# A change to a kernel

A Trainium2 kernel in Tile. Each change is traced through the code before it is run; then its result is given, and at the end why.

## The inputs

From the reference program:

~~~python
D_MODEL = 1024
BATCH = 1
SEQ = 512
DEPTH = 2
HEAD_DIM = 64
SWA_HEADS = 6
SWA_KV_HEADS = 2
SWA_GROUP = SWA_HEADS // SWA_KV_HEADS
SWA_WINDOW = 128
DIL_WINDOWS = (128, 512, 2048)
DIL_RATES = (1, 4, 16)
DIL_GROUPS = 3
DIL_HEADS_PER_GROUP = 2
DIL_HEADS = DIL_GROUPS * DIL_HEADS_PER_GROUP
MEM_HEADS = 4
MEM_LEN = 256
N_BUCKETS = 32
MAX_DISTANCE = 2048
SELF_HEADS = SWA_HEADS + DIL_HEADS
FFN_DIM = 2816
BLOCK = 128
N_BRANCH = 3
N_SANDWICH = 6
EPS = 1e-6
A_Q = SWA_HEADS * HEAD_DIM
A_KV = SWA_KV_HEADS * HEAD_DIM
B_W = DIL_HEADS * HEAD_DIM
C_W = MEM_HEADS * HEAD_DIM
P_IN = A_Q + 2 * A_KV + 3 * B_W + C_W
kernel_name = "hybrid_swa_dilated_memory_macaron_block"
_drawn_inputs = setup_inputs
def setup_inputs(seed: int = 0) -> dict:
    key = jax.random.key(seed)
    ks = jax.random.split(key, 20)
    f32 = jnp.float32
    def nrm(k, shape, fan_in):
        return jax.random.normal(k, shape, f32) * (fan_in ** -0.5)
    return {
        "x": jax.random.normal(ks[0], (BATCH, SEQ, D_MODEL), f32),
        "mem": jax.random.normal(ks[1], (BATCH, MEM_LEN, D_MODEL), f32),
        "rel_bias": 0.5 * jax.random.normal(ks[2], (N_BUCKETS, SELF_HEADS), f32),
        "norm_gain": 1.0 + 0.05 * jax.random.normal(ks[3], (DEPTH, N_SANDWICH, D_MODEL), f32),
        "mem_norm_gain": 1.0 + 0.05 * jax.random.normal(ks[4], (DEPTH, D_MODEL), f32),
        "w_ffn1_in": nrm(ks[5], (DEPTH, D_MODEL, 2 * FFN_DIM), D_MODEL),
        "w_ffn1_out": nrm(ks[6], (DEPTH, FFN_DIM, D_MODEL), FFN_DIM),
        "w_in": nrm(ks[7], (DEPTH, D_MODEL, P_IN), D_MODEL),
        "sinks": 0.5 * jax.random.normal(ks[8], (DEPTH, SWA_HEADS), f32),
        "w_mem_kv": nrm(ks[9], (DEPTH, D_MODEL, 2 * C_W), D_MODEL),
        "w_gate": nrm(ks[10], (DEPTH, D_MODEL, N_BRANCH * D_MODEL), D_MODEL),
        "b_gate": 0.01 * jax.random.normal(ks[11], (DEPTH, N_BRANCH, D_MODEL), f32),
        "w_br_a": nrm(ks[12], (DEPTH, A_Q, D_MODEL), A_Q),
        "w_br_b": nrm(ks[13], (DEPTH, B_W, D_MODEL), B_W),
        "w_br_c": nrm(ks[14], (DEPTH, C_W, D_MODEL), C_W),
        "w_o": nrm(ks[15], (DEPTH, D_MODEL, D_MODEL), D_MODEL),
        "w_ffn2_in": nrm(ks[16], (DEPTH, D_MODEL, 2 * FFN_DIM), D_MODEL),
        "w_ffn2_out": nrm(ks[17], (DEPTH, FFN_DIM, D_MODEL), FFN_DIM),
    }
def setup_inputs(seed=0):
    import zlib
    import numpy as np
    out = dict(_drawn_inputs(seed))
    spreads = {}
    factors = {'sinks': 5.46, 'b_gate': 8.0}
    for name, (base, spread) in spreads.items():
        noise = np.random.default_rng([zlib.crc32(name.encode()), seed]).standard_normal(out[name].shape)
        drawn = base * np.exp(spread * noise) if base else spread * noise
        out[name] = __import__('jax').numpy.asarray(drawn.astype(out[name].dtype))
    for name, factor in factors.items():
        out[name] = (out[name] * factor).astype(out[name].dtype)
    return out
~~~

## The kernel

This version passes the check below. Parts that the changes do not touch are left out, as marked.

~~~python
from contextlib import ExitStack, contextmanager
import concourse.bass as bass
import concourse.tile as tile
from concourse import mybir
from concourse._compat import with_exitstack
F32 = mybir.dt.float32
F32R = mybir.dt.float32r
AF = mybir.ActivationFunctionType
ALU = mybir.AluOpType
PSUM = bass.MemoryType.PSUM
P = 128
S = 512
HF = 256
KD = 8
DEPTH = 2
EPS = 1e-6
N_BIG, N_RAW, N_WH, N_WL = 53, 4, 5, 5
AHEAD = 400
NEG = -1e30
CHUNKS = ((0, 8), (8, 8), (16, 6))
C_ID, C_J, C_Z1, C_Z2, C_M1, C_M2, C_N = 0, 128, 256, 388, 528, 532, 536
NA, NB1, NB2 = 383, 255, 63
O_A, O_B0, O_B1, O_B2 = 0, 383, 766, 1021
N_OH = 1084
@with_exitstack
def trunk(ctx, tc, xT, memT, rel, gains, mgains, sinks, bgate, w1i, w1o, wz, wkv, wg, wbr, wo, w2i, w2o,
          cst, oneh, out):
    nc = tc.nc
    def pool(name, bufs, space=None):
        kw = {"space": space} if space is not None else {}
        return ctx.enter_context(tc.tile_pool(name=name, bufs=bufs, **kw))
    const = pool("const", 1)
    xpool = pool("xpool", 1)
    big = pool("big", N_BIG)
    raw = pool("raw", N_RAW)
    whp = pool("whp", N_WH)
    wlp = pool("wlp", N_WL)
    scr = pool("scr", 16)
    sml = pool("sml", 4)
    mmp = pool("mmp", 4, PSUM)
    scp = pool("scp", 2, PSUM)
    ptp = pool("ptp", 1, PSUM)
    op = pool("op", 1, PSUM)
    dram = pool("dram", 1, bass.MemoryType.DRAM)
    def bank(pool_, name):
        return pool_.tile([P, 512], F32, tag="b", name=name)
    @contextmanager
    def prio(delta):
        at = tc.cur_priority
        tc.cur_priority = max(0, at + delta)
        yield
        tc.cur_priority = at
    cs = const.tile([P, C_N], F32, name="cs")
    nc.gpsimd.dma_start(cs, cst)
    ident = cs[:, C_ID:C_ID + P]
    ones = const.tile([P, 1], F32, name="ones")
    nc.vector.memset(ones, 1.0)
    mhalf = const.tile([P, 8], F32, name="mhalf")
    nc.vector.memset(mhalf, -0.5)
    gt = const.tile([P, DEPTH * 6 * KD], F32, name="gt")
    nc.gpsimd.dma_start(gt, gains)
    mg = const.tile([P, DEPTH * KD], F32, name="mg")
    nc.gpsimd.dma_start(mg, mgains)
    bg = const.tile([P, DEPTH * 24], F32, name="bg")
    nc.gpsimd.dma_start(bg, bgate)
    sk = const.tile([P, DEPTH * 6], F32, name="sk")
    nc.gpsimd.dma_start(sk, bass.AP(tensor=sinks.tensor, offset=sinks.offset, ap=[[0, P], [1, DEPTH * 6]]))
    X = []
    for f in range(KD):
        t = xpool.tile([P, S], F32, tag=f"x{f}", name=f"x{f}")
        nc.sync.dma_start(t[:, :HF], xT[f * P:(f + 1) * P, :HF])
        X.append(t)
    with prio(AHEAD):
        for f in range(KD):
            nc.gpsimd.dma_start(X[f][:, HF:], xT[f * P:(f + 1) * P, HF:])
    nc.vector.tensor_scalar(bg, bg, 0.5, None, op0=ALU.mult)
    for l in range(DEPTH):
        for n in (1, 5):
            c = (l * 6 + n) * KD
            nc.vector.tensor_scalar(gt[:, c:c + KD], gt[:, c:c + KD], 0.5, None, op0=ALU.mult)
    def gcol(l, n, f):
        c = (l * 6 + n) * KD + f
        return gt[:, c:c + 1]
    def load(units, inter=False):
        kt, n = units[0][0].shape[1:]
        step = 1024 // n
        spans = [(k0, min(step, kt - k0)) for k0 in range(0, kt, step)]
        res = [[] for _ in units]
        order = [(u, sp) for sp in spans for u in range(len(units))] if inter else \
            [(u, sp) for u in range(len(units)) for sp in spans]
        with prio(-AHEAD):
            for u, (k0, kk) in order:
                src, nm = units[u]
                c = kk * n
                r = raw.tile([P, 1024], F32, tag="raw", name=f"raw_{nm}_{k0}")
                h = whp.tile([P, 1024], F32R, tag="wh", name=f"wh_{nm}_{k0}")
                lo = wlp.tile([P, 1024], F32R, tag="wl", name=f"wl_{nm}_{k0}")
                nc.sync.dma_start(r[:, :c].rearrange("p (k n) -> p k n", n=n), src[:, k0:k0 + kk])
                nc.scalar.copy(h[:, :c], r[:, :c])
                nc.vector.tensor_tensor(lo[:, :c], r[:, :c], h[:, :c].bitcast(F32), op=ALU.subtract)
                for k in range(kk):
                    res[u].append((h[:, k * n:(k + 1) * n], lo[:, k * n:(k + 1) * n]))
        return res
    def split(src, nm, scale=None):
        h = big.tile([P, S], F32R, tag="b", name="h_" + nm)
        lo = big.tile([P, S], F32R, tag="b", name="l_" + nm)
        if scale is None:
            nc.scalar.copy(h, src)
            nc.vector.tensor_tensor(lo, src, h.bitcast(F32), op=ALU.subtract)
        else:
            nc.scalar.activation(h, src, AF.Copy, scale=scale)
            nc.vector.scalar_tensor_tensor(lo, src, scale, h.bitcast(F32), op0=ALU.mult, op1=ALU.subtract)
        return h, lo
    def mm3(dst, w, wc, x, tok, first, last):
        wh, wl = w
        xh, xl = x
        nc.tensor.matmul(dst, wh[:, wc], xh[:, tok], start=first, stop=False)
        nc.tensor.matmul(dst, wh[:, wc], xl[:, tok], start=False, stop=False)
        nc.tensor.matmul(dst, wl[:, wc], xh[:, tok], start=False, stop=last)
    ALL = slice(0, S)
    HALVES = (slice(0, HF), slice(HF, S))
    def cols(j):
        return slice(j * P, (j + 1) * P)
    def group(specs, xs, tok, kouter, nm):
        n = tok.stop - tok.start
        per = 512 // n
        res = []
        for i in range(len(specs)):
            if i % per == 0:
                b = bank(mmp, f"{nm}{i}")
            res.append(b[:, i % per * n:(i % per + 1) * n])
        K = len(xs)
        if kouter:
            order = [(k, i) for k in range(K) for i in range(len(specs))]
        else:
            order = [(k, i) for i in range(len(specs)) for k in range(K)]
        for k, i in order:
            w, j = specs[i]
            mm3(res[i], w[k], cols(j), xs[k], tok, k == 0 and (not kouter or i % per == 0),
                k == K - 1 and (not kouter or i % per == per - 1))
        return res
    def rstd_cols(accs, n, nm):
        c = n // P
        st = bank(ptp, "st_" + nm)
        for i in range(c):
            for j, a in enumerate(accs):
                nc.tensor.matmul(st[:, i:i + 1], a[:, i * P:(i + 1) * P], ones, start=j == 0,
                                 stop=j == len(accs) - 1)
        v = sml.tile([P, 4], F32, tag="var", name="var_" + nm)
        nc.vector.tensor_scalar(v[:, :c], st[:, :c], 1.0 / (KD * P), EPS, op0=ALU.mult, op1=ALU.add)
        r = sml.tile([P, 4], F32, tag="rstd", name="rstd_" + nm)
        nc.gpsimd.tensor_tensor(r[:, :c], v[:, :c], mhalf[:, :c], op=ALU.pow)
        return r
    def rows(colv, c, nm):
        b = bank(scp, "row_" + nm)
        for i in range(c):
            nc.tensor.matmul(b[:, i * P:(i + 1) * P], colv[:, i:i + 1].to_broadcast([P, P]), ident,
                             start=True, stop=True)
        return b
    def square(src, nm):
        q = scr.tile([P, HF], F32, tag="s", name="sq_" + nm)
        nc.scalar.activation(q, src, AF.Square)
        return q
    def sumsq(acc, src, nm):
        q = square(src, nm)
        if acc is not None:
            nc.gpsimd.tensor_tensor(q, acc, q, op=ALU.add)
        return q
    class Hs:
        pass
    def new_h(nm):
        h = Hs()
        h.t = [(big.tile([P, S], F32R, tag="b", name=f"hh{k}_{nm}"),
                big.tile([P, S], F32R, tag="b", name=f"hl{k}_{nm}")) for k in range(KD)]
        h.R = big.tile([P, S], F32, tag="b", name="R_" + nm)
        return h
    def pre_tile(h, f, tok, l, n):
        hh, hl = h.t[f]
        g = gcol(l, n, f)
        nc.scalar.activation(hh[:, tok], X[f][:, tok], AF.Copy, scale=g)
        nc.vector.scalar_tensor_tensor(hl[:, tok], X[f][:, tok], g, hh[:, tok].bitcast(F32),
                                       op0=ALU.mult, op1=ALU.subtract)
    def pre_stat(h, tok, nm):
        acc = None
        for f in range(KD):
            acc = sumsq(acc, X[f][:, tok], nm)
        b = rows(rstd_cols([acc], HF, nm), 2, nm)
        nc.scalar.copy(h.R[:, tok], b[:, :HF])
    def post_tile(Y, b, f, tok, l, n):
        t = scr.tile([P, HF], F32, tag="s", name="upd")
        nc.vector.scalar_tensor_tensor(t, Y[f][:, tok], gcol(l, n, f), b[:, :HF], op0=ALU.mult, op1=ALU.mult)
        nc.vector.tensor_tensor(X[f][:, tok], X[f][:, tok], t, op=ALU.add)
    def tail(Y, accs, specs, xs, l, n, nxt, nm, finish):
        h = new_h(nm) if nxt is not None else None
        stats = []
        for i, tok in enumerate(HALVES):
            got = group(specs, xs, tok, True, f"y{i}_{nm}")
            acc, rest = accs[i], []
            for j, p in enumerate(got):
                finish(4 + j, tok, p)
                if j < 2:
                    acc = sumsq(acc, Y[4 + j][:, tok], nm)
                else:
                    rest.append(square(Y[4 + j][:, tok], nm))
            stats.append([acc] + rest)
        for i, tok in enumerate(HALVES):
            b = rows(rstd_cols(stats[i], HF, f"p{i}{nm}"), 2, f"p{i}{nm}")
            for f in range(KD):
                post_tile(Y, b, f, tok, l, n)
                if nxt is not None:
                    pre_tile(h, f, tok, nxt[0], nxt[1])
                else:
                    nc.sync.dma_start(out[f * P:(f + 1) * P, tok], X[f][:, tok])
            if nxt is not None:
                pre_stat(h, tok, f"q{i}{nm}")
        return h
    def ffn(l, h, wi, wout, n_post, nxt, nm):
        Y = [None] * KD
        accs = None
        for ci, (c0, cn) in enumerate(CHUNKS):
            U = []
            for g in range(c0 // 2, (c0 + cn) // 2):
                first = g == 0
                wa, wb = load([(wi[l, g, 0], f"a{g}{nm}"), (wi[l, g, 1], f"b{g}{nm}")], first)
                xs = h.t
                specs = [(wa, 0), (wa, 1), (wb, 0), (wb, 1)]
                uu = [big.tile([P, S], F32, tag="b", name=f"u{g}{j}{nm}") for j in range(2)]
                for tok in (HALVES if first else (ALL,)):
                    n = tok.stop - tok.start
                    got = group(specs, xs, tok, first, f"ab{g}{nm}")
                    for j in range(2):
                        pa, pb = got[j], got[2 + j]
                        s = big.tile([P, S], F32, tag="b", name="s")
                        nc.vector.tensor_tensor(s[:, :n], pa, h.R[:, tok], op=ALU.mult)
                        nc.scalar.activation(s[:, :n], s[:, :n], AF.Silu)
                        nc.gpsimd.tensor_tensor(s[:, :n], s[:, :n], h.R[:, tok], op=ALU.mult)
                        nc.vector.tensor_tensor(uu[j][:, tok], pb, s[:, :n], op=ALU.mult)
                for j in range(2):
                    U.append(split(uu[j], f"u{g}{j}{nm}"))
            lastc = ci == len(CHUNKS) - 1
            def finish(f, tok, p, ci=ci):
                if ci == 0:
                    if Y[f] is None:
                        Y[f] = big.tile([P, S], F32, tag="b", name=f"y{f}{nm}")
                    nc.scalar.copy(Y[f][:, tok], p)
                else:
                    nc.vector.tensor_tensor(Y[f][:, tok], Y[f][:, tok], p, op=ALU.add)
            for fg in range(2):
                w = load([(wout[l, fg, :, c0:c0 + cn, :], f"o{ci}{fg}{nm}")])[0]
                specs = [(w, j) for j in range(4)]
                if lastc and fg == 1:
                    h = tail(Y, accs, specs, U, l, n_post, nxt, nm, finish)
                else:
                    got = group(specs, U, ALL, fg == 0, f"y{ci}{fg}{nm}")
                    for j, p in enumerate(got):
                        finish(4 * fg + j, ALL, p)
                    if lastc:
                        accs = [None, None]
                        for f in range(4):
                            for i, tok in enumerate(HALVES):
                                accs[i] = sumsq(accs[i], Y[f][:, tok], nm)
        return h
    h = new_h("s")
    for tok in HALVES:
        for f in range(KD):
            pre_tile(h, f, tok, 0, 0)
        pre_stat(h, tok, f"s{tok.start}")
    Rm = const.tile([P, HF], F32, name="Rm")
    rm = const.tile([P, 2], F32, name="rm")
    def mem_tile(f, nm):
        t = scr.tile([P, HF], F32, tag="s", name=f"mem{f}{nm}")
        nc.sync.dma_start(t, memT[f * P:(f + 1) * P, :])
        return t
    def mem_norm():
        acc = None
        for f in range(KD):
            acc = sumsq(acc, mem_tile(f, "n"), "m")
        r = rstd_cols([acc], HF, "m")
        nc.vector.tensor_copy(rm, r[:, :2])
        b = rows(r, 2, "m")
        nc.scalar.copy(Rm, b[:, :HF])
    def memory(l):
        hs = []
        for f in range(KD):
            m = mem_tile(f, f"l{l}")
            t = big.tile([P, 2, HF], F32R, tag="b", name=f"mh{f}{l}")
            g = mg[:, l * KD + f:l * KD + f + 1]
            nc.scalar.activation(t[:, 0], m, AF.Copy, scale=g)
            nc.vector.scalar_tensor_tensor(t[:, 1], m, g, t[:, 0].bitcast(F32), op0=ALU.mult, op1=ALU.subtract)
            hs.append((t[:, 0], t[:, 1]))
        kc = big.tile([P, 2, HF], F32, tag="b", name=f"kc{l}")
        vc = big.tile([P, 2, HF], F32, tag="b", name=f"vc{l}")
        w = load([(wkv[l, 0], f"kc{l}")])[0]
        got = group([(w, 0), (w, 1)], hs, slice(0, HF), False, f"kc{l}")
        for j in range(2):
            nc.vector.tensor_tensor(kc[:, j], got[j], Rm, op=ALU.mult)
        w = load([(wkv[l, 1], f"vc{l}")])[0]
        b = bank(mmp, f"vc{l}")
        for j in range(2):
            p = b[:, j * HF:(j + 1) * HF]
            for k in range(KD):
                mm3(p, hs[k], cols(j), w[k], slice(0, HF), k == 0, k == KD - 1)
            nc.scalar.activation(vc[:, j], p, AF.Copy, scale=rm[:, j:j + 1])
        return kc, vc
    bt = dram.tile([5, P, S], F32, name="bt")
    def tables():
        tb = scr.tile([33, 12], F32, tag="tb", name="tb", bufs=1)
        nc.vector.memset(tb, 1.0)
        nc.gpsimd.dma_start(tb[:32], rel)
        vec = dram.tile([12, 384], F32, name="vec")
        for i, (o, n, h0, nh) in enumerate(((O_A, NA, 0, 6), (O_B0, NA, 6, 2), (O_B1, NB1, 8, 2),
                                            (O_B2, NB2, 10, 2))):
            oh = big.tile([P, S], F32, tag="b", name=f"oh{i}")
            nc.gpsimd.dma_start(oh[:33, :n], oneh[:, o:o + n])
            p = bank(scp, f"vec{i}")
            nc.tensor.matmul(p[:nh, :n], tb[:, h0:h0 + nh], oh[:33, :n], start=True, stop=True)
            v = big.tile([P, S], F32, tag="b", name=f"vec{i}")
            nc.vector.tensor_copy(v[:nh, :n], p[:nh, :n])
            nc.gpsimd.dma_start(vec[h0:h0 + nh, :n], v[:nh, :n])
        for hd in range(12):
            w = 256 if hd < 8 else P
            bf = big.tile([P, S], F32, tag="b", name=f"bf{hd}")
            if hd < 10:
                src = bass.AP(tensor=vec.tensor, offset=vec.offset + hd * 384, ap=[[1, P], [1, w]])
                nc.gpsimd.dma_start(bf[:, :w], src)
            else:
                nc.vector.memset(bf[:, :w], NEG)
                src = bass.AP(tensor=vec.tensor, offset=vec.offset + hd * 384, ap=[[1, 32], [1, 32]])
                for q in range(4):
                    nc.gpsimd.dma_start(bf[32 * q:32 * q + 32, 32 * (3 - q):32 * (4 - q)], src)
            p = bank(scp, f"b{hd}")
            nc.tensor.matmul(p[:, :w], cs[:, C_J:C_J + P], bf[:, :w], start=True, stop=True)
            t = scr.tile([P, 256], F32, tag="s", name=f"bias{hd}")
            nc.scalar.copy(t[:, :w], p[:, :w])
            pair, at = (hd % 3, hd // 3 * 256) if hd < 6 else (3, (hd - 6) * 256) if hd < 8 else (4, (hd - 8) * P)
            nc.gpsimd.dma_start(bt[pair, :, at:at + w], t[:, :w])
    def mix(l, h, nm):
        Z = {}
        KC, VC = memory(l)
        BT = []
        for i in range(5):
            t = big.tile([P, S], F32, tag="b", name=f"bias{i}{nm}")
            nc.sync.dma_start(t, bt[i])
            BT.append(t)
        def z_out(names, got, tok):
            n = tok.stop - tok.start
            for nme, p in zip(names, got):
                kind = nme[0]
                rate = {"qb1": 4, "kb1": 4, "vb1": 4, "qb2": 16, "kb2": 16, "vb2": 16}.get(nme, 1)
                if nme not in Z:
                    Z[nme] = big.tile([P, S], F32, tag="b", name=f"{nme}{nm}")
# ... lines 352 to 360 left out
        def z_group(units, halves):
            names = [n for _, ns in units for n in ns]
            w = load([(wz[l, u], f"z{u}{nm}") for u, _ in units], halves)
            specs = [(x, j) for x in w for j in range(2)]
            for tok in (HALVES if halves else (ALL,)):
                got = group(specs, h.t, tok, halves, f"z{units[0][0]}{nm}")
                z_out(names, got, tok)
        def token_major(nme):
            p = bank(ptp, "vt" + nme)
            for i in range(4):
                nc.tensor.transpose(p[:, cols(i)], Z[nme][:, cols(i)], ident)
            v = big.tile([P, S], F32, tag="b", name=f"V{nme}{nm}")
            nc.scalar.copy(v, p)
            return v
        def soft(nblk, src, bias, scol, name):
            mx = sml.tile([P, 4], F32, tag="mx", name="mx" + name, bufs=6)
            for i, (sp, w) in enumerate(src):
                if bias is not None:
                    s = scr.tile([P, 256], F32, tag="s", name="s" + name)
# ... lines 380 to 385 left out
            nm_ = sml.tile([P, 4], F32, tag="nm", name="nm" + name, bufs=6)
# ... lines 387 to 391 left out
        def exps(src, nm_, name):
            d = sml.tile([P, 4], F32, tag="d", name="d" + name, bufs=6)
            res = []
            for i, (sp, w) in enumerate(src):
                e = scr.tile([P, 256], F32, tag="s", name="e" + name)
                nc.scalar.activation(e[:, :w], sp, AF.Exp, bias=nm_[:, i:i + 1], accum_out=d[:, i:i + 1])
                res.append((e[:, :w], w))
            return res, d
        def transposed(pt, name):
            pieces = [e[:, c:c + P] for e, w in pt for c in range(0, w, P)]
            res = []
            for b0 in range(0, len(pieces), 4):
                n = min(4, len(pieces) - b0)
                b = bank(ptp, f"pt{b0}{name}")
                for i in range(n):
                    nc.tensor.transpose(b[:, cols(i)], pieces[b0 + i], ident)
                t = big.tile([P, S], F32, tag="b", name=f"pt{name}")
                nc.scalar.copy(t[:, :n * P], b[:, :n * P])
                res += [t[:, cols(i)] for i in range(n)]
            return res
        def banded(qt, kt, g, name):
            q, k = qt[64 * g:64 * g + 64], kt[64 * g:64 * g + 64]
            b0, b1 = bank(scp, "sa" + name), bank(scp, "sb" + name)
            src = []
            for b, bk, o in ((0, b0, 0), (1, b0, P), (2, b1, 0), (3, b1, 256)):
                k0 = max(b - 1, 0) * P
                w = (b + 1) * P - k0
                nc.tensor.matmul(bk[:, o:o + w], q[:, cols(b)], k[:, k0:k0 + w], start=True, stop=True)
                src.append((bk[:, o:o + w], w))
            return src
        def own(qt, kt, g, name):
            q, k = qt[64 * g:64 * g + 64], kt[64 * g:64 * g + 64]
            b0 = bank(scp, "so" + name)
            src = []
            for b in range(4):
                nc.tensor.matmul(b0[:, cols(b)], q[:, cols(b)], k[:, cols(b)], start=True, stop=True)
                src.append((b0[:, cols(b)], P))
            return src
        def norm_p(pt, rd):
            for i, (e, w) in enumerate(pt):
                nc.gpsimd.tensor_scalar(e, e, rd[:, i:i + 1], 1.0, op0=ALU.mult, op1=ALU.mult)
        def pv(o, g, V, vcol, T, kind):
            i = 0
            for b in range(4):
                ks = [b] if kind == "own" else ([0] if b == 0 else [b - 1, b]) if kind == "band" else [0, 1]
                for j, kb in enumerate(ks):
                    lhs = V[:, kb * P + vcol:kb * P + vcol + 64] if kind != "mem" else V[:, kb, vcol:vcol + 64]
                    nc.tensor.matmul(o[64 * g:64 * g + 64, cols(b)], lhs, T[i], start=(j == 0),
                                     stop=(j == len(ks) - 1))
                    i += 1
        OT = {}
        def attend_mem():
            for j in range(2):
                o = bank(op, f"om{j}{nm}")
                for g in range(2):
# ... lines 447 to 457 left out
                    rd = sml.tile([P, 4], F32, tag="rd", name="rd" + name, bufs=6)
# ... lines 459 to 462 left out
        def attend_swa(va):
            for j in range(3):
                o = bank(op, f"oa{j}{nm}")
                for g in range(2):
# ... lines 467 to 472 left out
                    es = sml.tile([P, 4], F32, tag="es", name="es" + name)
                    nc.scalar.activation(es, nm_, AF.Exp, bias=scol)
                    nc.vector.tensor_tensor(d, d, es, op=ALU.add)
                    rd = sml.tile([P, 4], F32, tag="rd", name="rd" + name, bufs=6)
# ... lines 477 to 480 left out
        def attend_dil(V):
            st = sml.tile([P, 3, 4, 2, 2], F32, tag="st", name="st" + nm, bufs=1)
            os_ = []
            for gi in range(3):
# ... lines 485 to 496 left out
                t = big.tile([P, S], F32, tag="b", name=f"ob{gi}{nm}")
# ... lines 498 to 500 left out
            for gi in (1, 2):
                p = bank(ptp, f"nat{gi}{nm}")
                for r in range(4):
                    m = sml.tile([P, 4, 4], F32, tag="nm4", name=f"nm4{gi}{r}{nm}")
# ... lines 505 to 509 left out
                t = sml.tile([P, 4, 2, 2], F32, tag="nat", name=f"nat{gi}{nm}")
                nc.vector.tensor_copy(t.rearrange("p b s j -> p (b s j)"), p[:, :16])
                nat.append(t)
            lo = sml.tile([P, 4, 2], F32, tag="lo", name="lo" + nm)
            nc.vector.tensor_tensor(lo, nat[0][:, :, 0], nat[1][:, :, 0], op=ALU.min)
            nc.vector.tensor_tensor(lo, lo, nat[2][:, :, 0], op=ALU.min)
            wgt = sml.tile([P, 3, 4, 2], F32, tag="wgt", name="wgt" + nm)
# ... lines 517 to 519 left out
            den = sml.tile([P, 3, 4, 2], F32, tag="den", name="den" + nm)
# ... lines 521 to 524 left out
            rd = sml.tile([P, 4, 2], F32, tag="rdb", name="rdb" + nm)
            nc.vector.reciprocal(rd, den[:, 0])
            for gi in range(3):
                nc.vector.tensor_tensor(wgt[:, gi], wgt[:, gi], rd, op=ALU.mult)
                b = bank(scp, f"F{gi}{nm}")
                for i in range(4):
                    lhs = sml.tile([P, 2, 64], F32, tag="fl", name=f"fl{gi}{i}{nm}")
# ... lines 532 to 534 left out
                ob = big.tile([P, S], F32, tag="b", name=f"obn{gi}{nm}")
# ... lines 536 to 552 left out
        G = {}
        def gate(fp, br):
            w = load([(wg[l, fp, br], f"g{fp}{br}{nm}")])[0]
            got = group([(w, 0), (w, 1)], h.t, ALL, False, f"g{fp}{br}{nm}")
            for j in range(2):
                f = 2 * fp + j
                t = big.tile([P, S], F32, tag="b", name=f"g{f}{br}{nm}")
                nc.vector.tensor_tensor(t, got[j], h.R, op=ALU.mult)
                c = l * 24 + br * 8 + f
                nc.scalar.activation(t, t, AF.Tanh, bias=bg[:, c:c + 1], scale=0.5)
                G[f, br] = t
        MH = []
        order = [("a", 0), ("a", 1), ("a", 2), ("b", 0), ("b", 1), ("b", 2), ("c", 0), ("c", 1)]
        spans = {0: (0, 3), 1: (3, 6), 2: (6, 8)}
        for fp in range(4):
# ... lines 568 to 570 left out
            for j in range(2):
                f = 2 * fp + j
                acc = None
                for br in (2, 0, 1):
                    k0, k1 = spans[br]
                    p = group([(w[k0:k1], j)], [OT[o] for o in order[k0:k1]], ALL, False, f"p{f}{br}{nm}")[0]
                    t = G.pop((f, br))
                    nc.vector.scalar_tensor_tensor(t, t, 1.0, p, op0=ALU.add, op1=ALU.mult)
                    if acc is None:
                        acc = t
                    else:
                        nc.gpsimd.tensor_tensor(acc, acc, t, op=ALU.add)
                MH.append(split(acc, f"m{f}{nm}", scale=0.5))
        Y = [big.tile([P, S], F32, tag="b", name=f"ym{f}{nm}") for f in range(KD)]
        def finish(f, tok, p):
            nc.scalar.copy(Y[f][:, tok], p)
        for fg in range(2):
            w = load([(wo[l, fg], f"wo{fg}{nm}")])[0]
            specs = [(w, j) for j in range(4)]
            if fg == 0:
                got = group(specs, MH, ALL, False, f"yo{nm}")
                accs = [None, None]
                for j, p in enumerate(got):
                    finish(j, ALL, p)
                    for i, tok in enumerate(HALVES):
                        accs[i] = sumsq(accs[i], Y[j][:, tok], nm)
            else:
                return tail(Y, accs, specs, MH, l, 3, (l, 4), "w" + nm, finish)
    mem_norm()
    tables()
    for l in range(DEPTH):
        h = ffn(l, h, w1i, w1o, 1, (l, 2), f"A{l}")
        h = mix(l, h, f"M{l}")
        nxt = (l + 1, 0) if l + 1 < DEPTH else None
        h = ffn(l, h, w2i, w2o, 5, nxt, f"B{l}")
_EDGES = [0, 1, 2, 3, 4, 5, 6, 7, 8, 9, 10, 11, 12, 13, 14, 15, 16, 22, 30, 40, 54, 73, 99, 134, 182, 246, 332,
          450, 609, 825, 1117, 1513]
def _constants():
    import numpy as np
    p = np.arange(P)[:, None]
    x = np.arange(P)[None, :]
    cs = np.zeros((P, C_N), np.float32)
    cs[:, C_ID:C_ID + P] = p == x
    cs[:, C_J:C_J + P] = p == 127 - x
    y = np.arange(131)[None, :] - 3
    cs[:, C_Z1:C_Z1 + 131] = (y >= 0) & (y % 4 == 0) & (p % 32 == y // 4)
    y = np.arange(140)[None, :] - 12
    cs[:, C_Z2:C_Z2 + 140] = y == 16 * (p % 32 % 8) + p // 32
    b = np.arange(4)[None, :]
    cs[:, C_M1:C_M1 + 4] = p // 32 == b
    cs[:, C_M2:C_M2 + 4] = p % 32 // 8 == b
    oh = np.zeros((33, N_OH), np.float32)
    for o, n, top, rate, most in ((O_A, NA, 255, 1, 127), (O_B0, NA, 255, 1, 128), (O_B1, NB1, 127, 4, 127),
                                  (O_B2, NB2, 31, 16, 31)):
        for i in range(n):
            d = top - i
            if 0 <= d <= most:
                oh[sum(d * rate >= e for e in _EDGES) - 1, o + i] = 1.0
            else:
                oh[32, o + i] = NEG
    return cs, oh
def kernel(**inputs):
    import numpy as np
    import concourse.bacc as _bacc
    from concourse.bass_utils import run_bass_kernel_spmd as _run
    a = {k: np.asarray(v) for k, v in inputs.items()}
    L = DEPTH
    cs, oh = _constants()
    def ffn_in(w):
        return w.reshape(L, 8, P, 2, 11, 256).transpose(0, 4, 3, 2, 1, 5)
    def ffn_out(w):
        return w.reshape(L, 22, P, 2, 512).transpose(0, 3, 2, 1, 4)
    wi = a["w_in"].reshape(L, 8, P, 2048)
    qa = wi[..., :384].reshape(L, 8, P, 2, 3, 64).transpose(0, 1, 2, 4, 3, 5).reshape(L, 8, P, 3, P)
    rest = wi[..., 384:].reshape(L, 8, P, 13, P)
    ka, va, qb, kb, vb, qc = (rest[:, :, :, i:j] for i, j in ((0, 1), (1, 2), (2, 5), (5, 8), (8, 11), (11, 13)))
    order = [qc, qa, ka, va, qb[:, :, :, 0:1], kb[:, :, :, 0:1], vb[:, :, :, 0:1], qb[:, :, :, 1:2],
             kb[:, :, :, 1:2], vb[:, :, :, 1:2], qb[:, :, :, 2:3], kb[:, :, :, 2:3], vb[:, :, :, 2:3]]
    wz = np.concatenate(order, axis=3).reshape(L, 8, P, 8, 256).transpose(0, 3, 2, 1, 4)
    bra = a["w_br_a"].reshape(L, 2, 3, 64, 1024).transpose(0, 2, 1, 3, 4).reshape(L, 384, 1024)
    br = np.concatenate([bra, a["w_br_b"], a["w_br_c"]], axis=1)
# ... lines 652 to 672 left out
    ins, args = {}, []
    for name, v in arrays.items():
        v = np.ascontiguousarray(v)
        ins[f"in_{name}"] = v
        args.append(nc.dram_tensor(f"in_{name}", v.shape, mybir.dt.from_np(v.dtype), kind="ExternalInput").ap())
    args.append(nc.dram_tensor("out_xT", (1024, S), F32, kind="ExternalOutput").ap())
# ... lines 679 to 683 left out
~~~

## The check

Each version is built for the chip and then run in the instruction-level simulator with its race detector on. The run must end, and the outputs must be finite and agree with the reference within bounds. A version can fail by a data race, a semaphore race, a deadlock, NaN or inf, wrong values, a read of memory that it has not written, or a refusal by the build. The simulator fills memory that was never written with NaN and refuses most reads of bytes that still belong to an earlier tile. Tile gives a tile its slot at its first write; tiles of one tag take their slots in the order in which the code first writes them, while other ready work may be reordered; a deadlock over slots is found when the kernel is built.

## Change 1, to the kernel above

~~~diff
--- before.py
+++ after.py
@@ -1,3 +1,4 @@
+import heapq
 from contextlib import ExitStack, contextmanager
 import concourse.bass as bass
 import concourse.tile as tile
@@ -22,55 +23,240 @@
 NA, NB1, NB2 = 383, 255, 63
 O_A, O_B0, O_B1, O_B2 = 0, 383, 766, 1021
 N_OH = 1084
+class Plan:
+    ENGINES = ("tensor", "vector", "scalar", "gpsimd", "sync")
+    class _Engine:
+        def __init__(self, plan, name):
+            self._plan, self._name = plan, name
+        def __getattr__(self, op):
+            return lambda *a, **k: self._plan._record(self._name, op, a, k)
+    class _Pool:
+        def __init__(self, plan, pool, bufs, reserve):
+            self.plan, self.pool, self.bufs, self.reserve = plan, pool, bufs, reserve
+        def tile(self, shape, dtype, name, tag="t", bufs=None):
+            kw = {} if bufs is None else {"bufs": bufs}
+            t = self.pool.tile(shape, dtype, tag=tag, name=name, **kw)
+            self.plan.home[t.tensor.name] = (self.pool.name if hasattr(self.pool, "name") else id(self.pool), tag)
+            self.plan.slots[self.plan.home[t.tensor.name]] = bufs or self.bufs
+            self.plan.reserve[self.plan.home[t.tensor.name]] = self.reserve
+            return t
+    def __init__(self, tc, ctx):
+        self.tc, self.ctx = tc, ctx
+        self.ops, self.hist = [], {}
+        self.home, self.slots, self.reserve = {}, {}, {}
+        self.rank = 0
+        for e in self.ENGINES:
+            setattr(self, e, Plan._Engine(self, e))
+    def pool(self, name, bufs, space=None, reserve=None):
+        kw = {"space": space} if space is not None else {}
+        return Plan._Pool(self, self.ctx.enter_context(self.tc.tile_pool(name=name, bufs=bufs, **kw)), bufs, reserve)
+    @contextmanager
+    def ranked(self, delta):
+        at = self.rank
+        self.rank = max(0, at + delta)
+        yield
+        self.rank = at
+    @staticmethod
+    def _box(ap):
+        dims = [tuple(d) for d in ap.ap]
+        width = dims[0][0]
+        t = ap.tensor
+        if type(t).__name__ == "DRamTensorHandle" or len(dims) < 2 or not width or ap.space == PSUM:
+            return t.name, 0, 1 << 40, 0, 1 << 40
+        p, f = divmod(ap.offset, width)
+        return t.name, p, p + dims[0][1], f, f + 1 + sum(s * (c - 1) for s, c in dims[1:])
+    @staticmethod
+    def _width(ap):
+        n = 1
+        for _, c in list(ap.ap)[1:]:
+            n *= c
+        return n
+    def _record(self, engine, op, a, k):
+        is_ap = lambda v: hasattr(v, "ap") and hasattr(v, "tensor")
+        outs = [k["out"]] if "out" in k else [a[0]]
+        ins = [v for v in a[0 if "out" in k else 1:] if is_ap(v)]
+        ins += [v for n, v in k.items() if n not in ("out", "accum_out") and is_ap(v)]
+        if k.get("accum_out") is not None:
+            outs.append(k["accum_out"])
+        i = len(self.ops)
+        preds, tiles = set(), set()
+        for group, write in ((ins, False), (outs, True)):
+            for ap in group:
+                if type(ap.tensor).__name__ == "DRamTensorHandle":
+                    continue
+                name, p0, p1, f0, f1 = self._box(ap)
+                tiles.add(name)
+                old = self.hist.setdefault(name, [])
+                keep = []
+                for e in old:
+                    j, w, q0, q1, g0, g1 = e
+                    hit = p0 < q1 and q0 < p1 and f0 < g1 and g0 < f1
+                    if hit and (write or w) and j != i:
+                        preds.add(j)
+                    if not (write and p0 <= q0 and q1 <= p1 and f0 <= g0 and g1 <= f1):
+                        keep.append(e)
+                keep.append((i, write, p0, p1, f0, f1))
+                self.hist[name] = keep
+        cost = self._cost(engine, op, outs, ins, k)
+        self.ops.append((engine, op, a, k, cost, preds, [t for t in tiles if t in self.home], self.rank))
+        self.rank += 1
+    def _cost(self, engine, op, outs, ins, k):
+        n = max(self._width(v) for v in outs + ins)
+        if op == "dma_start":
+            size = 1
+            for _, c in outs[0].ap:
+                size *= c
+            return (70 if engine == "sync" else 1000), 2000 + size * 4 / 330
+        if engine == "tensor":
+            n = self._width(outs[0])
+            t = max(n / 2.4, 54) * (4 if op == "matmul" and ins[0].dtype == F32 and n > 1 else 1)
+            return t, t + 180
+        psum = any(v.space == PSUM for v in outs + ins)
+        if engine == "scalar":
+            t = 100 + 0.833 * n + 93 * sum(is_ for is_ in (hasattr(k.get("scale"), "ap"), hasattr(k.get("bias"), "ap"),
+                                                         k.get("accum_out") is not None))
+        elif engine == "vector":
+            slow = {"tensor_copy": 1.04 if psum else 0.52, "tensor_scalar": 1.04 if psum else 0.52, "memset": 0.3,
+                    "reciprocal": 8.4}
+            t = 70 + slow.get(op, 1.04) * n
+        else:
+            t = 630 if k.get("op") == ALU.pow else 100 + {"tensor_tensor": 2.2, "tensor_copy": 3.4}.get(op, 0.91) * n
+        return t, t + 130
+    def run(self):
+        ops = self.ops
+        n = len(ops)
+        succ = [[] for _ in range(n)]
+        wait = [0] * n
+        uses, first = {}, {}
+        for i, (_, _, _, _, _, preds, tiles, rank) in enumerate(ops):
+            wait[i] = len(preds)
+            for j in preds:
+                succ[j].append(i)
+            for t in tiles:
+                uses[t] = uses.get(t, 0) + 1
+                first.setdefault(t, (rank, i))
+        queue = {}
+        for t, r in sorted(first.items(), key=lambda x: x[1]):
+            queue.setdefault(self.home[t], []).append(t)
+        head = {h: 0 for h in queue}
+        free = {h: self.slots[h] for h in queue}
+        placed = set()
+        ready = {e: [] for e in self.ENGINES}
+        idle = {e: 0.0 for e in self.ENGINES}
+        dma = 0.0
+        events, order, now = [], [], 0.0
+        def fits(i):
+            need = {}
+            for t in ops[i][6]:
+                if t not in placed:
+                    need.setdefault(self.home[t], []).append(t)
+            for h, ts in need.items():
+                if free[h] < len(ts):
+                    return False
+                front = queue[h][head[h]] in ts
+                r = self.reserve[h]
+                if not front and (r is None or free[h] - len(ts) < r):
+                    return False
+            return True
+        for i in range(n):
+            if not wait[i]:
+                heapq.heappush(ready[ops[i][0]], (ops[i][7], i))
+        while len(order) < n:
+            moved = False
+            for e in self.ENGINES:
+                if idle[e] > now:
+                    continue
+                skipped, got = [], None
+                while ready[e] and len(skipped) < 24:
+                    x = heapq.heappop(ready[e])
+                    if fits(x[1]):
+                        got = x[1]
+                        break
+                    skipped.append(x)
+                for x in skipped:
+                    heapq.heappush(ready[e], x)
+                if got is None:
+                    continue
+                moved = True
+                busy, done = ops[got][4]
+                if ops[got][1] == "dma_start":
+                    dma = max(dma, now) + done - 2000
+                    done = dma + 2000 - now
+                idle[e] = now + busy
+                order.append(got)
+                for t in ops[got][6]:
+                    if t not in placed:
+                        placed.add(t)
+                        h = self.home[t]
+                        free[h] -= 1
+                        while head[h] < len(queue[h]) and queue[h][head[h]] in placed:
+                            head[h] += 1
+                heapq.heappush(events, (now + busy, 0, got))
+                heapq.heappush(events, (now + done, 1, got))
+            if moved:
+                continue
+            if not events:
+                raise RuntimeError("no operation can go on")
+            now = events[0][0]
+            while events and events[0][0] <= now:
+                _, kind, i = heapq.heappop(events)
+                for j in succ[i]:
+                    same = ops[j][0] == ops[i][0] and ops[i][1] != "dma_start"
+                    if same == (kind == 0):
+                        wait[j] -= 1
+                        if not wait[j]:
+                            heapq.heappush(ready[ops[j][0]], (ops[j][7], j))
+                if kind:
+                    for t in ops[i][6]:
+                        uses[t] -= 1
+                        if not uses[t]:
+                            free[self.home[t]] += 1
+        self.length = now
+        with self.tc.manual_schedule():
+            for i in order:
+                e, op, a, k = ops[i][:4]
+                getattr(getattr(self.tc.nc, e), op)(*a, **k)
 @with_exitstack
 def trunk(ctx, tc, xT, memT, rel, gains, mgains, sinks, bgate, w1i, w1o, wz, wkv, wg, wbr, wo, w2i, w2o,
           cst, oneh, out):
-    nc = tc.nc
-    def pool(name, bufs, space=None):
-        kw = {"space": space} if space is not None else {}
-        return ctx.enter_context(tc.tile_pool(name=name, bufs=bufs, **kw))
-    const = pool("const", 1)
-    xpool = pool("xpool", 1)
-    big = pool("big", N_BIG)
+    nc = Plan(tc, ctx)
+    pool = nc.pool
+    const = pool("const", 1, reserve=0)
+    xpool = pool("xpool", 1, reserve=0)
+    big = pool("big", N_BIG, reserve=8)
     raw = pool("raw", N_RAW)
     whp = pool("whp", N_WH)
     wlp = pool("wlp", N_WL)
-    scr = pool("scr", 16)
-    sml = pool("sml", 4)
+    scr = pool("scr", 16, reserve=4)
+    sml = pool("sml", 4, reserve=1)
     mmp = pool("mmp", 4, PSUM)
     scp = pool("scp", 2, PSUM)
     ptp = pool("ptp", 1, PSUM)
     op = pool("op", 1, PSUM)
-    dram = pool("dram", 1, bass.MemoryType.DRAM)
+    dram = pool("dram", 1, bass.MemoryType.DRAM, reserve=0)
     def bank(pool_, name):
         return pool_.tile([P, 512], F32, tag="b", name=name)
-    @contextmanager
-    def prio(delta):
-        at = tc.cur_priority
-        tc.cur_priority = max(0, at + delta)
-        yield
-        tc.cur_priority = at
-    cs = const.tile([P, C_N], F32, name="cs")
+    cs = const.tile([P, C_N], F32, tag="cs", name="cs")
     nc.gpsimd.dma_start(cs, cst)
     ident = cs[:, C_ID:C_ID + P]
-    ones = const.tile([P, 1], F32, name="ones")
+    ones = const.tile([P, 1], F32, tag="ones", name="ones")
     nc.vector.memset(ones, 1.0)
-    mhalf = const.tile([P, 8], F32, name="mhalf")
+    mhalf = const.tile([P, 8], F32, tag="mhalf", name="mhalf")
     nc.vector.memset(mhalf, -0.5)
-    gt = const.tile([P, DEPTH * 6 * KD], F32, name="gt")
+    gt = const.tile([P, DEPTH * 6 * KD], F32, tag="gt", name="gt")
     nc.gpsimd.dma_start(gt, gains)
-    mg = const.tile([P, DEPTH * KD], F32, name="mg")
+    mg = const.tile([P, DEPTH * KD], F32, tag="mg", name="mg")
     nc.gpsimd.dma_start(mg, mgains)
-    bg = const.tile([P, DEPTH * 24], F32, name="bg")
+    bg = const.tile([P, DEPTH * 24], F32, tag="bg", name="bg")
     nc.gpsimd.dma_start(bg, bgate)
-    sk = const.tile([P, DEPTH * 6], F32, name="sk")
+    sk = const.tile([P, DEPTH * 6], F32, tag="sk", name="sk")
     nc.gpsimd.dma_start(sk, bass.AP(tensor=sinks.tensor, offset=sinks.offset, ap=[[0, P], [1, DEPTH * 6]]))
     X = []
     for f in range(KD):
         t = xpool.tile([P, S], F32, tag=f"x{f}", name=f"x{f}")
         nc.sync.dma_start(t[:, :HF], xT[f * P:(f + 1) * P, :HF])
         X.append(t)
-    with prio(AHEAD):
+    with nc.ranked(AHEAD):
         for f in range(KD):
             nc.gpsimd.dma_start(X[f][:, HF:], xT[f * P:(f + 1) * P, HF:])
     nc.vector.tensor_scalar(bg, bg, 0.5, None, op0=ALU.mult)
@@ -88,7 +274,7 @@
         res = [[] for _ in units]
         order = [(u, sp) for sp in spans for u in range(len(units))] if inter else \
             [(u, sp) for u in range(len(units)) for sp in spans]
-        with prio(-AHEAD):
+        with nc.ranked(-AHEAD):
             for u, (k0, kk) in order:
                 src, nm = units[u]
                 c = kk * n
@@ -192,7 +378,7 @@
         nc.vector.tensor_tensor(X[f][:, tok], X[f][:, tok], t, op=ALU.add)
     def tail(Y, accs, specs, xs, l, n, nxt, nm, finish):
         h = new_h(nm) if nxt is not None else None
-        stats = []
+        rs = []
         for i, tok in enumerate(HALVES):
             got = group(specs, xs, tok, True, f"y{i}_{nm}")
             acc, rest = accs[i], []
@@ -202,19 +388,19 @@
                     acc = sumsq(acc, Y[4 + j][:, tok], nm)
                 else:
                     rest.append(square(Y[4 + j][:, tok], nm))
-            stats.append([acc] + rest)
+            rs.append(rows(rstd_cols([acc] + rest, HF, f"p{i}{nm}"), 2, f"p{i}{nm}"))
         for i, tok in enumerate(HALVES):
-            b = rows(rstd_cols(stats[i], HF, f"p{i}{nm}"), 2, f"p{i}{nm}")
             for f in range(KD):
-                post_tile(Y, b, f, tok, l, n)
+                post_tile(Y, rs[i], f, tok, l, n)
                 if nxt is not None:
                     pre_tile(h, f, tok, nxt[0], nxt[1])
                 else:
                     nc.sync.dma_start(out[f * P:(f + 1) * P, tok], X[f][:, tok])
-            if nxt is not None:
+        if nxt is not None:
+            for i, tok in enumerate(HALVES):
                 pre_stat(h, tok, f"q{i}{nm}")
         return h
-    def ffn(l, h, wi, wout, n_post, nxt, nm):
+    def ffn(l, h, wi, wout, n_post, nxt, nm, aside=None):
         Y = [None] * KD
         accs = None
         for ci, (c0, cn) in enumerate(CHUNKS):
@@ -237,6 +423,8 @@
                         nc.vector.tensor_tensor(uu[j][:, tok], pb, s[:, :n], op=ALU.mult)
                 for j in range(2):
                     U.append(split(uu[j], f"u{g}{j}{nm}"))
+                if g == 1 and aside is not None:
+                    aside()
             lastc = ci == len(CHUNKS) - 1
             def finish(f, tok, p, ci=ci):
                 if ci == 0:
@@ -265,8 +453,8 @@
         for f in range(KD):
             pre_tile(h, f, tok, 0, 0)
         pre_stat(h, tok, f"s{tok.start}")
-    Rm = const.tile([P, HF], F32, name="Rm")
-    rm = const.tile([P, 2], F32, name="rm")
+    Rm = const.tile([P, HF], F32, tag="Rm", name="Rm")
+    rm = const.tile([P, 2], F32, tag="rm", name="rm")
     def mem_tile(f, nm):
         t = scr.tile([P, HF], F32, tag="s", name=f"mem{f}{nm}")
         nc.sync.dma_start(t, memT[f * P:(f + 1) * P, :])
@@ -281,13 +469,15 @@
         nc.scalar.copy(Rm, b[:, :HF])
     def memory(l):
         hs = []
-        for f in range(KD):
-            m = mem_tile(f, f"l{l}")
-            t = big.tile([P, 2, HF], F32R, tag="b", name=f"mh{f}{l}")
-            g = mg[:, l * KD + f:l * KD + f + 1]
-            nc.scalar.activation(t[:, 0], m, AF.Copy, scale=g)
-            nc.vector.scalar_tensor_tensor(t[:, 1], m, g, t[:, 0].bitcast(F32), op0=ALU.mult, op1=ALU.subtract)
-            hs.append((t[:, 0], t[:, 1]))
+        with nc.ranked(-AHEAD):
+            for f in range(KD):
+                m = mem_tile(f, f"l{l}")
+                t = big.tile([P, 2, HF], F32R, tag="b", name=f"mh{f}{l}")
+                g = mg[:, l * KD + f:l * KD + f + 1]
+                nc.scalar.activation(t[:, 0], m, AF.Copy, scale=g)
+                nc.vector.scalar_tensor_tensor(t[:, 1], m, g, t[:, 0].bitcast(F32), op0=ALU.mult,
+                                               op1=ALU.subtract)
+                hs.append((t[:, 0], t[:, 1]))
         kc = big.tile([P, 2, HF], F32, tag="b", name=f"kc{l}")
         vc = big.tile([P, 2, HF], F32, tag="b", name=f"vc{l}")
         w = load([(wkv[l, 0], f"kc{l}")])[0]
@@ -302,12 +492,12 @@
                 mm3(p, hs[k], cols(j), w[k], slice(0, HF), k == 0, k == KD - 1)
             nc.scalar.activation(vc[:, j], p, AF.Copy, scale=rm[:, j:j + 1])
         return kc, vc
-    bt = dram.tile([5, P, S], F32, name="bt")
+    bt = dram.tile([5, P, S], F32, tag="bt", name="bt")
     def tables():
         tb = scr.tile([33, 12], F32, tag="tb", name="tb", bufs=1)
         nc.vector.memset(tb, 1.0)
         nc.gpsimd.dma_start(tb[:32], rel)
-        vec = dram.tile([12, 384], F32, name="vec")
+        vec = dram.tile([12, 384], F32, tag="vec", name="vec")
         for i, (o, n, h0, nh) in enumerate(((O_A, NA, 0, 6), (O_B0, NA, 6, 2), (O_B1, NB1, 8, 2),
                                             (O_B2, NB2, 10, 2))):
             oh = big.tile([P, S], F32, tag="b", name=f"oh{i}")
@@ -596,13 +786,15 @@
                         accs[i] = sumsq(accs[i], Y[j][:, tok], nm)
             else:
                 return tail(Y, accs, specs, MH, l, 3, (l, 4), "w" + nm, finish)
-    mem_norm()
-    tables()
+    def aside():
+        mem_norm()
+        tables()
     for l in range(DEPTH):
-        h = ffn(l, h, w1i, w1o, 1, (l, 2), f"A{l}")
+        h = ffn(l, h, w1i, w1o, 1, (l, 2), f"A{l}", aside if l == 0 else None)
         h = mix(l, h, f"M{l}")
         nxt = (l + 1, 0) if l + 1 < DEPTH else None
         h = ffn(l, h, w2i, w2o, 5, nxt, f"B{l}")
+    nc.run()
 _EDGES = [0, 1, 2, 3, 4, 5, 6, 7, 8, 9, 10, 11, 12, 13, 14, 15, 16, 22, 30, 40, 54, 73, 99, 134, 182, 246, 332,
           450, 609, 825, 1117, 1513]
 def _constants():
~~~

### Trace

1. Hunks, in order.
   - `import heapq`.
   - New class `Plan`. It records every engine call, computes predecessors itself in `_record`, simulates a list schedule in `run`, then issues the calls in that order under `manual_schedule`.
   - `nc = Plan(tc, ctx)`. Pools now carry `reserve`: const 0, xpool 0, big 8, scr 4, sml 1, dram 0; raw, whp, wlp and the PSUM pools get None.
   - Explicit tags replace default tags on const and dram tiles. `prio` becomes `ranked`.
   - `tail` builds both `rows` banks (scp) before the post loop, and `pre_stat` moves after both halves.
   - `ffn` gets `aside`, which runs `mem_norm` and `tables` after `g == 1` of the first ffn.
   - `memory` loads its mem tiles at rank -400.
   - `nc.run()` ends the trunk.

2. Tags and pools. Previously these `const.tile` calls had no tag, only a `name=`. The new `tag="cs"`, `"ones"`, `"mhalf"`, `"gt"`, `"mg"`, `"bg"`, `"sk"`, `"Rm"`, `"rm"`, `"bt"` and `"vec"` are those same names, so each keeps a tag of its own. No space changes.

3. `tail`. Each pass of the first loop calls `rstd_cols` (ptp, 1 slot) and `rows` (scp, 2 slots). Both `rs[0]` and `rs[1]` stay live until their eight `post_tile` calls, and nothing between needs a third scp bank. `pre_stat` asks for scp only after `rs` has been read. Can the order lock? The post ops use vector, X, scr and big only, so they release scp. It closes. `pre_stat` reads X after `post_tile` wrote it, which holds for each half.

4. PSUM accumulation. Could the planner interleave two groups inside one bank? `_box` returns the whole tensor when `ap.space == PSUM`, so every matmul to a tile hits the earlier one as a write and they keep recorded order. The `start` on the first matmul of a bank therefore still comes first. Two tiles never share a live bank. This closes on `return t.name, 0, 1 << 40, 0, 1 << 40`.

5. SBUF dependencies. For a tile slice `[[row, p], [1, w]]`, `divmod(ap.offset, width)` gives partition and column. A broadcast such as `colv[:, i:i + 1].to_broadcast([P, P])` has step 0 and yields width 1, still overlapping its writer. `accum_out` is added to `outs`. History entries are dropped only when a write covers them, and that write already took them as predecessors. This part holds for the printed calls.

6. DRAM dependencies. The recorder says `if type(ap.tensor).__name__ == "DRamTensorHandle": continue` before any history is kept. External inputs need no order. However `vec` and `bt` are DRAM tiles that the kernel itself writes and then reads:
   - write: `nc.gpsimd.dma_start(vec[h0:h0 + nh, :n], v[:nh, :n])`
   - read: `src = bass.AP(tensor=vec.tensor, offset=vec.offset + hd * 384, ap=[[1, P], [1, w]])`, then `nc.gpsimd.dma_start(bf[:, :w], src)`.

   If the tile's handle is of that class, the read gets no predecessor.

7. Does another class of handle rescue it? Then `_box` runs on both. With `vec.offset` 0, the write for i = 0 is `[[384, 6], [1, 383]]`, so width 384, rows 0..6, columns 0..383. The read for hd = 0 has width 1: `divmod(0, 1)` gives p 0..128, f 0..256, which hits. For hd = 1 the offset is 384, p is 384..512, and no write box (rows up to 12) overlaps. So hd = 1 to 9 still get no predecessor. Either way at least nine reads of `vec` are unordered in the plan.

8. Is the order then really reversed? `run` pushes every op with `wait[i] == 0` at time 0. On gpsimd those are the five constant loads, eight X half loads, four `oh` loads and the `bf` loads for hd below 10 (their `bf` tile is fresh). Loads for hd 10 and 11 wait for the memset. The heap takes the lowest rank among READY ops, so a waiting `vec` write does not hold back a later `bf` load.

9. Slots for `bf`. `fits` needs the front of the queue, or `free[h] - len(ts) >= 8`. Of big's 53 slots the first norm takes 16 + 1, and the first groups add a handful of `uu`, `s` and split tiles. Four `oh` tiles still leave more than 8, so `bf` is admitted out of turn.

10. When is the first `vec` write ready? It needs `oh0`, the `vec0` matmul and the vector copy. `vec0` is an scp tile, and scp has reserve None, so it must be at the front of its queue, behind `row_s0`, `row_s256` and `row_m`. `row_s256` needs all X second halves, issued on gpsimd at 1000 ns each: 5 + 8 loads put the last near 13 us, plus 2 us landing, squares and adds. `row_m` then needs `pow`, a matmul for each column and two row matmuls. After that come `vec0` (about 640 ns plus 180) and the copy.

11. Gpsimd meanwhile. It has gaps: the 2 us landing of the last X half, then the stretch from `pow` of "m" through `rows`, `vec0` and the copy, each longer than one 1000 ns issue. Four gaps are absorbed by `oh` loads; but `vec0` itself needs `oh0` at least 2000 ns after its issue, while gpsimd goes on to `oh1`, `oh2`, `oh3` and then `bf0` or `bf1`. Lower-rank adds fill some of the time, but each dependency chain leaves room. All nine or ten reads would have to stay behind three writes by chance, including hd 8 and 9 behind the third write. The greedy loop makes that very unlikely.

12. What follows on issue. `manual_schedule` receives the `bf` load before the `vec` write. Tile's own tracking follows the order of its calls, so it sees a read of a tile not yet written and orders the later write after it; it cannot restore the meaning. The load fetches bytes of `vec` that nothing has written. In the simulator they would be NaN. If the handle is of that class, the same gap exists for `nc.sync.dma_start(t, bt[i])` in `mix`, though many weight loads of lower rank and the window of 24 hold those reads back longer.

13. DMA queue order as a rescue? The Trainium skill says of DMA that the same queue does not order a read behind an earlier write, and here the read is issued first in any case.

14. Other places. Omitted lines (attend_*, soft, z_out) go through the same recorder and are not needed. A slot deadlock in the plan would raise "no operation can go on"; the reserve keeps fronts moving, and no cycle shows in the printed lines.

15. Forecast. The decisive fault is the missing DRAM dependency on `vec`: a read planned ahead of its write. It should show first as a read of memory never written. A refusal by the builder for the same cause, or NaN from those bytes, is the nearest alternative. A pass would need every `bf` load to fall behind its write by luck.

Verdict before the run: it reads memory that it has not written, or goes out of bounds (chance of passing: 13 in 100).

### Result

The version produced NaN or inf.

~~~text
NonfiniteError: vec_223 has 32768 nan elements, 100%
~~~

## Trying a fix

Step 6 found it: `vec_223` is the DRAM tile `vec`, and 32768 is 128 x 256, one `bf[:, :w]` load, wholly unwritten. The recorder must keep DRAM tiles from its own pools, as whole tensors because step 7's boxes mismatch. This also orders `bt[i]`.

~~~diff
--- before.py
+++ after.py
@@ -60,5 +60,5 @@
     def _box(ap):
         dims = [tuple(d) for d in ap.ap]
-        width = dims[0][0]
+        width = dims[0][0] if ap.space != bass.MemoryType.DRAM else 0
         t = ap.tensor
         if type(t).__name__ == "DRamTensorHandle" or len(dims) < 2 or not width or ap.space == PSUM:
@@ -83,5 +83,5 @@
         for group, write in ((ins, False), (outs, True)):
             for ap in group:
-                if type(ap.tensor).__name__ == "DRamTensorHandle":
+                if ap.tensor.name not in self.home:
                     continue
                 name, p0, p1, f0, f1 = self._box(ap)
~~~

Each `vec` load now has the last `vec` write as predecessor, the writes form a chain, and the `bt` reads follow all twelve `bt` writes. `vec` and `bt` each need one slot and have one. The chained writes use only tiles earlier in their queues, so no slot cycle appears. What remains is a second fault behind the first, in left-out calls or in the later plan. Chance of passing: 71 in 100.

The patched version passed the check.

The run confirms that ordering the kernel's own DRAM tiles is enough for the check; the patched version was not run on a chip. The patch cures the fault, with more order than needed: whole-tensor boxes chain the disjoint writes to `vec` and to `bt`, which gives up their overlap in the plan. No run tested the `width` line alone, so its need is unproven. The printed lines show no further place to mend.

## Why change 1 failed

A scheduler that reorders calls must keep every write ahead of the reads that use it, scratch in DRAM included. Here the skip by handle class in `_record` drops that order if `vec` has that class. Under another class `_box` would keep it only for the load of head 0, since a hand-built pattern with first step 1 is boxed by a different width. Before the change Tile received the calls in code order, write before read.

A chip would be harmed: the program itself reads before it writes, so the bias table of each head loaded early would come from whatever HBM held (not run).

The trace in hindsight. The cause was forecast rightly, though not the form of the report. Steps 6 to 8 decided it.

Step 15 is false in "first as a read of memory never written": the report was a nonfinite read of `vec_223`. Step 3 is too narrow in "vector, X, scr and big only": `post_tile` also reads the gains in `gt`, and `pre_tile` in the same loop calls `nc.scalar.activation`; the scp argument stands.

Steps 10 and 11 estimate times by the plan's own costs; the result settles that at least one read did overtake its write. Which handle class `vec` has stays open, as does whether `bt` reads were also early. The patched version covers both tiles.

To carry over. Where a kernel computes its own dependencies before reordering, check that DRAM scratch tiles it writes and reads back are recorded, and that hand-built access patterns compare with sliced ones in the same coordinates.
